# A change to a kernel

A Trainium2 kernel in raw Bass. Each change is traced through the code before it is run; then its result is given, and at the end why.

## The inputs

From the reference program:

~~~python
D_MODEL = 1024
BATCH = 1
SEQ = 512
DEPTH = 1
DEC_BATCH = 8
DEC_SEQ = 4
PAST_LEN = 1024
PAGE_SIZE = 128
D_A = D_MODEL // 2
G_A = 4
C_G = D_A // G_A
CHUNK = 128
HEAD_DIM = 64
H_G = 8
GROUPS = ((128, 1), (512, 4), (2048, 16))
N_GROUPS = 3
N_HEADS_B = H_G * N_GROUPS
D_QKV = N_HEADS_B * HEAD_DIM
D_B_OUT = H_G * HEAD_DIM
N_KEYS = 129
SUB_BLOCK = 128
ROT_DIM = HEAD_DIM // 4
ROPE_THETA = 500000.0
D_FF = 4 * D_MODEL
D_PLE = 256
D_IN = 2 * D_A + 3 * D_QKV + 2 * D_MODEL
EPS = 1e-6
NEG = -1e30
kernel_name = "gated_gmlp_dilated_attn_decoder_step"
_drawn_inputs = setup_inputs
def setup_inputs(seed: int = 0) -> dict:
    key = jax.random.key(seed)
    ks = jax.random.split(key, 32)
    f32 = jnp.float32
    def nrm(k, shape, scale=1.0):
        return jax.random.normal(k, shape, f32) * scale
    def gain(k, shape):
        return 1.0 + 0.05 * jax.random.normal(k, shape, f32)
    out = {
        "x_prompt": nrm(ks[0], (BATCH, SEQ, D_MODEL)),
        "x_sample": nrm(ks[1], (DEC_BATCH, DEC_SEQ, D_MODEL)),
        "p_prompt": nrm(ks[2], (DEPTH, BATCH, SEQ, D_PLE)),
        "p_sample": nrm(ks[3], (DEPTH, DEC_BATCH, DEC_SEQ, D_PLE)),
        "cache_kv_w128": nrm(ks[4], (DEPTH, DEC_BATCH, 2, min(GROUPS[0][0], PAST_LEN), H_G, HEAD_DIM)),
        "cache_kv_w512": nrm(ks[5], (DEPTH, DEC_BATCH, 2, min(GROUPS[1][0], PAST_LEN), H_G, HEAD_DIM)),
        "cache_kv_w2048": nrm(ks[6], (DEPTH, DEC_BATCH, 2, min(GROUPS[2][0], PAST_LEN), H_G, HEAD_DIM)),
        "g_mix": gain(ks[7], (DEPTH, D_MODEL)),
        "w_in": nrm(ks[8], (DEPTH, D_MODEL, D_IN), D_MODEL ** -0.5),
        "g_v": gain(ks[9], (DEPTH, D_A)),
        "w_s": nrm(ks[10], (DEPTH, G_A, CHUNK, CHUNK), CHUNK ** -0.5),
        "b_s": 1.0 + 0.1 * nrm(ks[11], (DEPTH, G_A, CHUNK)),
        "g_q": gain(ks[12], (DEPTH, HEAD_DIM)),
        "g_k": gain(ks[13], (DEPTH, HEAD_DIM)),
        "w_oa": nrm(ks[14], (DEPTH, D_A, D_MODEL), D_A ** -0.5),
        "w_ob": nrm(ks[15], (DEPTH, D_B_OUT, D_MODEL), D_B_OUT ** -0.5),
        "w_o": nrm(ks[16], (DEPTH, D_MODEL, D_MODEL), D_MODEL ** -0.5),
        "g_ffn": gain(ks[17], (DEPTH, D_MODEL)),
        "w_ff1": nrm(ks[18], (DEPTH, D_MODEL, D_FF), D_MODEL ** -0.5),
        "w_ff2": nrm(ks[19], (DEPTH, D_FF, D_MODEL), D_FF ** -0.5),
        "g_ple": gain(ks[20], (DEPTH, D_MODEL)),
        "w_ple_gate": nrm(ks[21], (DEPTH, D_MODEL, D_MODEL), D_MODEL ** -0.5),
        "w_ple_proj": nrm(ks[22], (DEPTH, D_PLE, D_MODEL), D_PLE ** -0.5),
    }
    return out
def setup_inputs(seed=0):
    import zlib
    import numpy as np
    out = dict(_drawn_inputs(seed))
    spreads = {}
    factors = {'g_q': 8.0, 'g_ple': 23.658}
    for name, (base, spread) in spreads.items():
        noise = np.random.default_rng([zlib.crc32(name.encode()), seed]).standard_normal(out[name].shape)
        drawn = base * np.exp(spread * noise) if base else spread * noise
        out[name] = __import__('jax').numpy.asarray(drawn.astype(out[name].dtype))
    for name, factor in factors.items():
        out[name] = (out[name] * factor).astype(out[name].dtype)
    return out
~~~

## The kernel

This version passes the check below. Parts that the changes do not touch are left out, as marked.

~~~python
import numpy as np
import concourse.bass as bass
from concourse import mybir
from contextlib import ExitStack
F32, F32R, BF16 = mybir.dt.float32, mybir.dt.float32r, mybir.dt.bfloat16
ALU, ACT, AX = mybir.AluOpType, mybir.ActivationFunctionType, mybir.AxisListType
D, SEQ, NB, T = 1024, 512, 8, 4
NS = NB * T
NT = SEQ + NS
HALF = NT // 2
H, HD, NG = 8, 64, 3
WIN = (128, 512, 1024)
QKV = H * NG * HD
DA, DPLE, DFF = 512, 256, 4096
KD = D // 128
HP = 2 * KD + 1
EPS, SCALE = 1e-6, HD ** -0.5
GELU_A, GELU_B = 0.044715, 0.7978845608028654
# ... lines 19 to 29 left out
UNITS = []
# ... lines 31 to 109 left out
    _, kind, _, _, sub = UNITS[s]
    return sub == 0 and (kind in NATURAL or kind == "oa")
def stores_heads(u):
    _, kind, g, _, sub = UNITS[u]
# ... lines 114 to 141 left out
VALUES_END = CH_SLOT[CH_LAST["values", NG - 1]]
def kind_count(n):
    return sum(1 for c in CHUNKS[:n + 1] if c[0] == CHUNKS[n][0])
# ... lines 145 to 151 stand in the diff
    n = 0
    order = []
    for s in range(SLOTS):
# ... lines 155 to 210 left out
STEPS = {s: small_steps(s) for s in range(SLOTS)}
def build(nc, t):
    ctx = ExitStack()
    with ctx:
        base = (nc.sbuf_base + 31) // 32 * 32
        A_H = 0
        A_W = A_H + 2 * KD * NT * 4
# ... lines 218 to 220 left out
        A_V = A_QK1 + KD * NT * 4
        A_O = A_V + KD * NT * 4
# ... lines 223 to 225 left out
        A_R = A_F + 4096 + 8192
        A_S = A_R + RING * 4096
        ends = [0]
        def sb(name, shape, dt, at):
            size = int(np.prod(shape[1:])) * (2 if dt == BF16 else 4)
            ends[0] = max(ends[0], at + size)
            return nc.alloc_sbuf_tensor_at(name, shape, dt, offset=base + at)
        h_hi = sb("h_hi", [128, KD, NT], F32R, A_H)
        h_lo = sb("h_lo", [128, KD, NT], F32R, A_H + KD * NT * 4)
        w_raw = sb("w_raw", [128, 2, 1024], F32, A_W)
        w_hi = sb("w_hi", [128, 2, 2048], F32R, A_W + 8192)
        w_lo = sb("w_lo", [128, 2, 2048], F32R, A_W + 8192 + 16384)
# ... lines 238 to 255 left out
        O_blk = sb("O_blk", [128, 4, H, 66], F32, A_O)
        O2 = sb("O2", [128, 4, H, 66], F32, A_O)
        O0 = sb("O0", [128, 4, H, 66], F32, A_O + OB)
        O1 = sb("O1", [128, 4, H, 66], F32, A_O + 2 * OB)
        b_nat = sb("b_nat", [128, 4, H * HD], F32, A_O + 2 * OB)
        ws_nat = sb("ws_nat", [128, 4, 128], F32, A_O)
        ws_tril = sb("ws_tril", [128, 4, 128], F32, A_O + 2048)
        thb = sb("thb", [128, KD, NT], F32, A_O)
        rb = sb("rb", [128, NT], F32, A_O + 2 * NT * 4)
        ss = sb("ss", [128, NT], F32, A_O + 3 * NT * 4)
        sqf = sb("sqf", [128, 2, NT], F32, A_O + 4 * NT * 4)
        xT = sb("xT", [128, KD, NT], F32, A_X)
# ... lines 268 to 275 stand in the diff
        xn = sb("xn", [128, 4, D], F32, A_R)
        xs = sb("xs", [NS, D], F32, A_R + 16384)
        pT_hi = sb("pT_hi", [128, 2, NT], F32R, A_R)
# ... lines 279 to 281 left out
        at = A_S
        Qb = sb("Qb", [128, 512], F32, at); at += 2048
        acc = sb("acc", [128, 2, 512], F32, at); at += 4096
        sc = sb("sc", [128, 33, H], F32, at); at += 33 * H * 4
        sm = sb("sm", [128, 8, H], F32, at); at += 8 * H * 4
        vn = sb("vn", [128, 512], F32, at); at += 2048
        vas = vn[NG * NS:128]
        Sn = sb("Sn", [NS, 256], F32, at); at += 1024
        A_K = at
        identb = sb("identb", [128, 128], BF16, A_K)
        masks = sb("masks", [128, 5, 128], BF16, A_K + 256)
        ident = sb("ident", [128, 128], F32, A_K + 1792)
# ... lines 294 to 302 left out
        ones = sb("ones", [128, 128], F32, A_K + 2304)
# ... lines 304 to 306 left out
        gcol = sb("gcol", [128, 3, KD], F32, A_K + 3968)
        mhalf = sb("mhalf", [128, 32], F32, A_K + 4064)
        st = sb("st", [128, 2, 32], F32, A_K + 4192)
# ... lines 310 to 324 left out
        gm = pb("gm", [128, 4, 512])
        psT = pb("psT", [128, 2, 512])
        psSO = pb("psSO", [128, 2, 512])
        psS, psO = psSO[:, 0], psSO[:, 1]
        def sem(name):
            return ctx.enter_context(nc.semaphore(name))
        w_landed = [[sem(f"w_landed{x}{hh}") for hh in range(2)] for x in range(3)]
        w_hi_done, w_lo_done = sem("w_hi_done"), sem("w_lo_done")
        unit_ready, unit_out, z_used = sem("unit_ready"), sem("unit_out"), sem("z_used")
        gain_scaled = sem("gain_scaled")
        act_sums = sem("act_sums")
        sq_ready, ssq_ready, rstd_ready = sem("sq_ready"), sem("ssq_ready"), sem("rstd_ready")
        lo_rows = sem("lo_rows")
        fin_ready = sem("fin_ready")
        fin_stored = [sem("fin_stored0"), sem("fin_stored1"), sem("heads_stored")]
        gelu_arg, gelu_tanh = sem("gelu_arg"), sem("gelu_tanh")
        v_stored = [[sem(f"v_stored{g}_{i}") for i in range(2)] for g in range(NG)]
        vn_stored, v_residues = [sem(f"vn_stored{g}") for g in range(NG)], [sem(f"v_residues{i}") for i in range(2)]
        t_ready, t_out, s_ready, max_ready = sem("t_ready"), sem("t_out"), sem("s_ready"), sem("max_ready")
        mask_written = sem("mask_written")
        exp_done, pv_ready, o_out = sem("exp_done"), sem("pv_ready"), sem("o_out")
        o_moved = sem("o_moved")
        chunk_landed = [sem(f"chunk_landed{r}") for r in range(RING)]
        late_landed = [sem(f"late_landed{r}") for r in range(RING)]
        q_landed, keys_used, values_used = sem("q_landed"), sem("keys_used"), sem("values_used")
        cache_copied = sem("cache_copied")
        MERGED = {UNIT["ob", m]: m for m in range(KD)}
        smp_masked, smp_exp, smp_den = sem("smp_masked"), sem("smp_exp"), sem("smp_den")
        top_row, top_all, top_exp, den_all, acc_ready = sem("top_row"), sem("top_all"), sem("top_exp"), sem("den_all"), sem("acc_ready")
        va_sq, va_rstd, va_done, va_stored = sem("va_sq"), sem("va_rstd"), sem("va_done"), sem("va_stored")
# ... lines 355 to 361 stand in the diff
        x2_in, p_in = sem("x2_in"), sem("p_in")
        x_gained, xc_summed, xc_hi_done, xc_lo_done = sem("x_gained"), sem("xc_summed"), sem("xc_hi_done"), sem("xc_lo_done")
        w_summed, part_out = sem("w_summed"), sem("part_out")
        half_ready, half_z, half_x = sem("half_ready"), sem("half_z"), sem("half_x")
        xsq, ss_done, hid_hi, hid_lo = sem("xsq"), sem("ss_done"), sem("hid_hi"), sem("hid_lo")
        n_sum, n_ms, n_pow, n_diag, gate_tanh = (sem("n_sum"), sem("n_ms"), sem("n_pow"), sem("n_diag"), sem("gate_tanh"))
        zeroed, y_nat, y_stored = sem("zeroed"), sem("y_nat"), sem("y_stored")
        dve_step, pool_step, act_step = sem("dve_step"), sem("pool_step"), sem("act_step")
        def wview(p, hh, j=None):
            if j is not None:
                if p < 4:
                    w, r0, c0 = t["w_ff1"], 0, j * 1024 + p * 256
                    v = w.rearrange("(k p) n -> p k n", p=128)
                else:
                    v = t["w_ff2"].rearrange("(k p) n -> p k n", p=128)
                    r0, c0 = j * 8, (p - 4) * 256
                return v[:, r0 + 4 * hh:r0 + 4 * hh + 4, c0:c0 + 256]
            if p >= P_PG:
                kind, g, i = "pg", 0, p - P_PG
            else:
                kind, g, i = PANELS[p]
            name, c0 = {"k": ("w_in", 2 * DA + QKV + g * 512 + i * 256), "q": ("w_in", 2 * DA + g * 512 + i * 256),
                        "v": ("w_in", 2 * DA + 2 * QKV + g * 512 + i * 256), "va": ("w_in", DA + i * 256), "u": ("w_in", i * 256),
                        "ga": ("w_in", 2 * DA + 3 * QKV + i * 256), "gb": ("w_in", 2 * DA + 3 * QKV + D + i * 256),
                        "oa": ("w_oa", i * 512), "ob": ("w_ob", i * 512), "wo": ("w_o", i * 256),
                        "pj": ("w_ple_proj", 0), "pg": ("w_ple_gate", i * 256)}[kind]
            n = COLS.get(kind, 256)
            nk = 1024 // n
            return t[name].rearrange("(k p) n -> p k n", p=128)[:, hh * nk:(hh + 1) * nk, c0:c0 + n]
        CONSTS, CONSTS2 = 16 * 9, 16 * 4
        def bc(ap, axis, n):
            v = ap.unsqueeze(axis)
            shape = list(v.shape)
            shape[axis] = n
            return v.broadcast_to(shape)
# ... lines 397 to 433 left out
        def s_bank(j):
            return gm[:, 3] if score_bank(j) else psS[:]
        def mask_of(j):
            g, _, pair = PIECES[j]
            return bc(masks[:, 2 + g], 1, 4) if g else bc(masks[:, 2:4], 1, 2) if pair else masks[:, 0:4]
        def x_bank(a, half):
            if a in (0, 3):
                return psT[:, half]
            if a == 1:
                return (psS, psO)[half][:]
            return gm[:, 2 + half]
        def raw(p, hh):
            return (w_raw[:, hh].rearrange("p (k n) -> p k n", k=4), w_more[hh], x_gain[hh][:, :, 0:256])[raw_set(p)]
        def w_pair(hi, n):
            return hi[:, n % 4 // 2, n % 2 * 1024:n % 2 * 1024 + 1024]
        def block_of(flat, m):
            return flat.rearrange("p (k n) -> p k n", k=4)[:, :, 128 * m:128 * m + 128]
        def banks(u):
            return (gm[:, 0:2], gm[:, 2:4], psT, psSO)[bank_pair(u)]
        block = ctx.enter_context(nc.Block())
        @block.sync
        def _(sp):
            def load_panel(p):
                q = raw_before(p)
                j = (p - P_FF) // FF_PANELS if P_FF <= p < P_PG else None
                for hh in range(2):
                    if q is not None:
                        sp.wait_ge(w_lo_done, SPLITS[q] + (4 - hh if seven(q) else hh + 1))
                    if raw_set(p) == 1 and raw_loads(p) == 1:
                        sp.wait_ge(unit_ready, PANEL_START[ff_panel(0, 2)])
                    if raw_set(p) == 2:
                        sp.wait_ge(xc_summed, 4)
                    nk = 1024 // (256 if p >= P_FF else COLS.get(PANELS[p][0], 256))
                    dst = raw(p, hh) if p >= P_FF else w_raw[:, hh].rearrange("p (k n) -> p k n", k=nk)
                    sp.dma_start(dst, wview((p - P_FF) % FF_PANELS if j is not None else p, hh, j)).then_inc(w_landed[raw_set(p)][hh], 16)
# ... lines 469 to 478 left out
            def load_queries(g):
                wait_heads(sp, "q", g)
                if g:
                    sp.wait_ge(keys_used, kind_count(CH_LAST["keys", g - 1]))
                src = q_rows[g].rearrange("(b t) f -> b t f", t=T)
                for tt in range(T):
# ... lines 485 to 491 stand in the diff
            for dst, name in ((identb, "c_identb"), (cs, "c_rot"), (masks, "c_masks"), (tril, "c_tril"), (kmask, "c_kmask")):
                sp.dma_start(dst[:], t[name]).then_inc(const_in, 16)
            for dst, name in ((gq_b, "g_q"), (gk_b, "g_k")):
                sp.dma_start(dst[:], t[name].partition_broadcast(128)).then_inc(const_in, 16)
            for s in range(SLOTS):
                p, kind, g, i, sub = UNITS[s]
                if sub == 0 and p + 1 < len(PANELS) and s != 54:
                    load_panel(p + 1)
                if s == 52:
                    load_panel(p + 2)
                if s == 0:
                    for i, name in ((1, "g_ffn"), (2, "g_ple")):
                        sp.dma_start(gcol[:, i], t[name].rearrange("(k p) -> p k", p=128),
                                     allow_slow_non_contiguous=True).then_inc(const_in, 16)
                if s == 4:
                    sp.wait_ge(h_lo_done, KD + 1)
# ... lines 508 to 536 left out
                if s == 59:
                    sp.dma_start(gv_b[:], t["g_v"].partition_broadcast(128)).then_inc(const2_in, 16)
                    sp.dma_start(bs_b[:], t["b_s"].partition_broadcast(128)).then_inc(const2_in, 16)
                if s == 86:
                    sp.wait_ge(values_used, kind_count(NCH - 1))
                    sp.dma_start(xn[:], t["x_prompt"].rearrange("(b p) d -> p b d", p=128)).then_inc(x2_in, 16)
                    sp.dma_start(xs[:], t["x_sample"]).then_inc(x2_in, 16)
# ... lines 544 to 549 left out
            for m0, m1 in ((0, 4), (4, 7), (7, 8)):
                cols = slice(128 * m0, 128 * m1)
# ... lines 552 to 566 left out
        def _(act):
# ... lines 568 to 620 left out
            def square_heads(u, rows, at, src, heads, r):
# ... lines 622 to 625 left out
                for x in range(heads):
                    last = nc.scalar.activation(sq[rows, r, HD * x:HD * x + HD], src[:, HD * x:HD * x + HD], ACT.Square,
                                                scale=HD ** -0.5, accum_out=st[at, a, c + x:c + x + 1])
                last.then_inc(act_sums, 1)
            def evacuate(u):
                p, kind, g, i, sub = UNITS[u]
                act.wait_ge(unit_ready, u + 1)
                if kind in NATURAL:
                    rows = 128 if sub < 2 else NS
# ... lines 635 to 655 left out
                elif kind == "v":
# ... lines 657 to 666 left out
                    cols = slice(256 * i, 256 * i + 256)
# ... lines 668 to 703 left out
            def gelu_tanh_of(u):
# ... lines 705 to 707 left out
                rows, n = (128, NT) if kind == "u" else (128, 512) if sub < 2 else (NS, 256)
                nc.scalar.activation(sq[0:rows, r, 0:n], sq[0:rows, r, 0:n], ACT.Tanh, scale=GELU_B).then_inc(gelu_tanh, 1)
            def square_samples(u):
# ... lines 711 to 715 left out
                nc.scalar.activation(sq[0:NS, r, 0:256], z[0:NS, r, 0:256], ACT.Square,
                                     scale=GELU_A ** 0.5 if UNITS[u][1] == "va" else HD ** -0.5).then_inc(sq_ready, 1)
# ... lines 718 to 730 left out
            def take_transposes(job):
# ... lines 732 to 735 left out
                if kind == "qk":
# ... lines 737 to 747 left out
                    if qk == "k":
                        act.wait_ge(fin_ready, kqn(u) + 1)
                        f = fin[:, sub]
                        cols = slice(256 * i, 256 * i + 256)
# ... lines 752 to 796 left out
                elif kind == "p":
                    k = job[1]
                    act.wait_ge(z_used, zc(UNIT["ob", 7]))
                    nc.scalar.copy(pT_hi[:, k, 0:SEQ], src).then_inc(h_hi_done, 1)
                    nc.scalar.copy(sqf[:, k, 0:SEQ], src).then_inc(t_out, 1)
                elif kind == "ps":
                    act.wait_ge(h_lo_done, HP + 2)
                    v = src[:, 0:2 * NS].rearrange("p (k n) -> p k n", k=2)
                    nc.scalar.copy(pT_hi[:, :, SEQ:NT], v).then_inc(h_hi_done, 1)
                    nc.scalar.copy(sqf[:, 0, 0:2 * NS].rearrange("p (k n) -> p k n", k=2), v).then_inc(t_out, 1)
            def take_output(j):
# ... lines 808 to 818 left out
                nc.scalar.copy(dst, psO[:, 0:W * n].rearrange("p (a d) -> p a d", d=W)).then_inc(o_out, 1)
            def store_sample_heads(u):
# ... lines 821 to 823 left out
                cols = slice(256 * i, 256 * i + 256)
                dst = t[f"kvs{g}"][:, 0, WIN[g] - T:WIN[g], cols] if qk == "k" else q_rows[g, :, cols]
                act.dma_start(dst, fs).then_inc(fin_stored[2], 16)
            def square_tile(a):
                rows = 128 if a < 4 else NS
                act.wait_ge(x_tile_in[a], 16)
                src = xn[:, a] if a < 4 else xs[:]
# ... lines 831 to 858 stand in the diff
            for s in range(SLOTS):
                p, kind, g, i, sub = UNITS[s]
                if s >= 1 and UNITS[s - 1][4] == 2 and UNITS[s - 1][1] in ("k", "q", "va"):
# ... lines 862 to 914 left out
                if s == 62:
# ... lines 916 to 919 left out
                    for a in range(5):
                        src = va[:, a] if a < 4 else vas
                        rows = slice(0, 128) if a < 4 else slice(NG * NS, 128)
# ... lines 923 to 964 left out
            def combined_hi(n):
                x, src, scale = ((2, 0, 1.0), (0, 1, 1.0), (1, 1, -1.0), (3, 1, 1.0))[n]
# ... lines 967 to 1018 left out
            for i in range(4):
# ... lines 1020 to 1022 left out
                for sub in range(2):
# ... lines 1024 to 1026 left out
                    if m == KD - 1:
                        for half in range(2):
                            act.wait_ge(half_z, half + 1)
                            cols = slice(half * HALF, (half + 1) * HALF)
                            nc.scalar.activation(z[:, r, cols], z[:, r, cols], ACT.Tanh, scale=0.5).then_inc(gate_tanh, 1)
                    else:
                        act.wait_ge(unit_out, u + 1)
                        nc.scalar.activation(z[:, r], z[:, r], ACT.Tanh, scale=0.5).then_inc(gate_tanh, 1)
# ... lines 1035 to 1038 left out
        def _(pe):
            def small_step(s, n):
                kind, what = STEPS[s][n]
                if kind == "transposes":
                    transposes(what)
                elif kind == "scores":
                    scores(what)
# ... lines 1046 to 1054 stand in the diff
                    norm_sum(1)
                if u == U_PG + 1 and g == 2:
                    norm_spread(1)
                if 0 < u < SLOTS and u != UNIT["wo", 0]:
                    n_steps = len(STEPS[u - 1])
                    for n in range(n_steps):
                        at = groups - 1 if STEPS[u - 1][n] == ("transposes", ("m1",)) else max(1, (n + 1) * groups // (n_steps + 1))
                        if at == g + 1:
                            small_step(u - 1, n)
            def panel_split(p, n, k):
# ... lines 1065 to 1070 stand in the diff
                if u >= 3:
# ... lines 1072 to 1080 stand in the diff
                            lh, ll = h_hi[:, k, tile], h_lo[:, k, tile]
                            out = gm[:, u % 3, n * x:n * x + n]
                        wh, wl = w_hi[:, r, k * n:k * n + n], w_lo[:, r, k * n:k * n + n]
                        if sub < 2:
# ... lines 1085 to 1087 left out
                        else:
                            if u == 2:
                                pe.wait_ge(h_lo_done, KD + 1)
                            both, out = hs[k // 4][:, k % 4], gm[0:2 * NS, u % 3, 0:n]
# ... lines 1092 to 1097 left out
            def block_unit(r, n, c0, nk, pair, rh, rl, k0=0, wait_k=None, u=0, split=None):
# ... lines 1099 to 1120 left out
            def unit(u):
# ... lines 1122 to 1124 left out
                else:
# ... lines 1126 to 1132 left out
                    elif kind in ("oa", "ob"):
                        k0 = 0 if kind == "oa" else 4
# ... lines 1135 to 1137 left out
                        last = block_unit(r, n, 128 * sub, 4, b2, x2_hi, x2_lo, k0, wk, u, split)
                    elif kind == "wo":
                        wk = (lambda k: (h_lo_done, KD + 1 + k + 1)) if (i, sub) == (0, 0) else None
                        last = block_unit(r, n, 128 * sub, KD, b2, h_hi, h_lo, 0, wk, u, split)
                    elif kind == "pj":
                        pe.wait_ge(h_lo_done, HP + 3)
                        last = block_unit(r, n, 128 * sub, 2, b2, pT_hi, pT_lo, split=split)
            def t_bank(job):
                n = TINDEX[job]
                if n >= 2:
# ... lines 1148 to 1154 stand in the diff
                    pe.wait_ge(h_lo_done, 4)
                    for k in range(KD):
                        last = nc.tensor.transpose(psS[:, NS * k:NS * k + NS], xs[:, 128 * k:128 * k + 128], ident[0:NS, 0:NS])
# ... lines 1158 to 1163 stand in the diff
                        last.then_inc(xt_ready, 1)
            def transposes(job):
                kind = job[0]
                out = t_bank(job)
                tr = nc.tensor.transpose
                if kind == "x":
                    k = job[1]
                    if k == 0:
                        pe.wait_ge(x2_in, 32)
                    for a in range(4):
                        last = tr(out[:, 128 * a:128 * a + 128], xn[:, a, 128 * k:128 * k + 128], ident[:])
                elif kind == "xs":
                    for k in range(KD):
                        last = tr(out[:, NS * k:NS * k + NS], xs[:, 128 * k:128 * k + 128], ident[0:NS, 0:NS])
                elif kind == "p":
# ... lines 1179 to 1236 left out
            def scores(job):
# ... lines 1238 to 1257 left out
                for at, qs, ks in blocks:
                    for jj in both:
                        hd = PIECES[jj][1]
                        rows, c = slice(64 * (hd % 2), 64 * (hd % 2) + 64), hd // 2
# ... lines 1262 to 1288 left out
            def norm_sum(n):
# ... lines 1290 to 1292 left out
                nc.tensor.matmul(psO[0:NS, 4:5], ss[:, SEQ:NT], ones[:, 0:1], start=True, stop=True).then_inc(n_sum, 1)
            def norm_spread(n):
                pe.wait_ge(n_diag, n + 1)
                nc.tensor.matmul(psS[:], ones[:], sqf[:, 0, 0:SEQ], start=True, stop=True)
                nc.tensor.matmul(psO[:, 0:NS], ones[0:NS, :], sqf[0:NS, 0, SEQ:NT], start=True, stop=True).then_inc(n_sum, 1)
            def y_transposes(m):
# ... lines 1299 to 1302 left out
                for a in range(4):
                    if m == KD - 1 and a % 2 == 0:
                        pe.wait_ge(half_x, a // 2 + 1)
                    nc.tensor.transpose(psT[:, n % 2, 128 * a:128 * a + 128], xT[:, m, 128 * a:128 * a + 128], ident[:])
                if m >= 1:
                    pe.wait_ge(y_nat, m)
                nc.tensor.transpose(psO[0:NS, 0:128], xT[:, m, SEQ:NT], ident[:]).then_inc(t_ready, 1)
            def busy(n):
# ... lines 1311 to 1326 stand in the diff
                        small_step(s - 1, n)
                unit(s)
                if s == UNIT["pj", 3]:
                    norm_sum(0)
            def weights_in(p):
                pe.wait_ge(w_hi_done, SPLITS[p] + 2)
                pe.wait_ge(w_lo_done, SPLITS[p] + 2)
# ... lines 1334 to 1343 left out
            def seven_products(p):
# ... lines 1345 to 1351 left out
                pe.wait_ge(w_lo_done, SPLITS[p] + 1)
                pair_free(u + 1)
                product(p, "p1", B, one, x11, True)
                pe.wait_ge(w_lo_done, SPLITS[p] + 2)
                pair_free(u)
                product(p, "p2", A, bd[0], x21, True)
                pe.wait_ge(w_lo_done, SPLITS[p] + 3)
# ... lines 1359 to 1361 left out
                pe.wait_ge(w_lo_done, SPLITS[p] + 4)
# ... lines 1363 to 1369 left out
            def early_and_late(p, early):
                j, u = (p - P_FF) // FF_PANELS, U_FF + 2 * (p - P_FF)
                r = PAIRS[p] // 2 % 2
                for k0, k1 in ((0, early), (early, KD)):
                    for sub in range(2):
                        if k0 == 0:
                            pair_free(u + sub)
                        for k in range(k0, k1):
                            if sub == 0:
                                if k % 4 == 0:
                                    pe.wait_ge(w_lo_done, SPLITS[p] + k // 4 + 1)
# ... lines 1381 to 1423 left out
        def _(dve):
# ... lines 1425 to 1430 left out
            def split_lo(pp, r):
                for hh in range(2):
                    dve.wait_ge(w_hi_done, pp * 2 + (hh + 1))
                    cols = slice(hh * 1024, hh * 1024 + 1024)
                    vec.tensor_tensor(w_lo[:, r, cols], w_raw[:, hh], w_hi[:, r, cols].bitcast(F32),
                                      ALU.subtract).then_inc(w_lo_done, 1)
            def half_lo(pp, hh):
                cols = slice(hh * 1024, hh * 1024 + 1024)
                dve.wait_ge(w_hi_done, pp * 2 + (hh + 1))
                vec.tensor_tensor(w_lo[:, pp % 2, cols], w_raw[:, hh], w_hi[:, pp % 2, cols].bitcast(F32),
                                  ALU.subtract).then_inc(w_lo_done, 1)
# ... lines 1442 to 1491 left out
            def combined_lo(n):
                x, src, scale = ((2, 0, 1.0), (0, 1, 1.0), (1, 1, -1.0), (3, 1, 1.0))[n]
# ... lines 1494 to 1505 left out
            def rotate_heads(u):
                _, qk, g, i, sub = UNITS[u]
                rows, nt = shape_kq(u)
# ... lines 1509 to 1519 left out
                f, at = heads_of(u), heads_rows(u)
# ... lines 1521 to 1535 left out
            def scale_heads(u):
                rows, nt = shape_kq(u)
# ... lines 1538 to 1554 left out
            def gelu_inner(u):
                rows, n = gelu_shape(u)
# ... lines 1557 to 1561 left out
            def gelu_outer(u):
                _, kind, g, i, sub = UNITS[u]
                rows, n = gelu_shape(u)
# ... lines 1565 to 1642 left out
            def norm_mean(n):
                dve.wait_ge(n_sum, 2 * n + 1)
                link(vec.tensor_scalar(st[:, 0, 16:20], psO[:, 0:4], 1.0 / D, EPS, ALU.mult, ALU.add))
                vec.tensor_scalar(st[0:NS, 0, 20:21], psO[0:NS, 4:5], 1.0 / D, EPS, ALU.mult, ALU.add).then_inc(n_ms, 1)
            def norm_diagonals(n):
# ... lines 1648 to 1650 left out
                vec.tensor_scalar(sqf[0:NS, 0, SEQ:NT], ident[0:NS, 0:NS], st[0:NS, 0, 20:21], None, ALU.mult).then_inc(n_diag, 1)
# ... lines 1652 to 1657 left out
            def gained_lo(n, m):
                dve.wait_ge(h_hi_done, 3 * KD + 3 + n * KD + m + 1)
                vec.scalar_tensor_tensor(out=h_lo[:, m], in0=xT[:, m], scalar=gcol[:, n + 1, m:m + 1], in1=h_hi[:, m].bitcast(F32),
                                         op0=ALU.mult, op1=ALU.subtract).then_inc(h_lo_done, 1)
# ... lines 1662 to 1666 left out
            def low_gates():
                wait_values(dve, 2)
                for gg in range(4):
                    dve.wait_ge(ab_hi, gg + 1)
# ... lines 1671 to 1706 stand in the diff
            for s in range(SLOTS):
                p, kind, g, i, sub = UNITS[s]
                tail = s >= 1 and UNITS[s - 1][1] in ("k", "q") and UNITS[s - 1][4] == 2
# ... lines 1710 to 1946 left out
            def finish_half(half):
                m, u = KD - 1, U_PG + KD - 1
                r = (zc(u) - 1) % 2
                cols = slice(half * HALF, (half + 1) * HALF)
                dve.wait_ge(half_ready, half + 1)
                vec.tensor_tensor(z[:, r, cols], banks(u)[:, half, 0:HALF], rb[:, cols], ALU.mult).then_inc(half_z, 1)
# ... lines 1953 to 1970 left out
            vec.tensor_copy(xs[:, 128 * KD - 128:128 * KD], psO[0:NS, 0:128]).then_inc(y_nat, 1)
        @block.gpsimd
        def _(pool):
            steps = [0]
            gp = nc.gpsimd
# ... lines 1976 to 1979 left out
            def inverse_root(ap):
                return gp.tensor_tensor(ap, ap, mhalf[0:ap.shape[0], 0:ap.shape[1]], ALU.pow)
            link(gp.memset(mhalf[:], -0.5))
            link(gp.memset(ones[:], 1.0))
            link(gp.memset(V[0][:, :, :, HD:HD + 1], 1.0))
            gp.memset(V[1][:, :, :, HD:HD + 1], 1.0).then_inc(zeroed, 1)
            for a in range(5):
                pool.wait_ge(x_sq, a + 1)
# ... lines 1988 to 1993 stand in the diff
                n = (WIN[2] - T) * 512 // 4
                pair, part = (x // 4, x % 4) if isinstance(x, int) else x
                src = t["cache2f"][bass.ds(pair, 1), T * 512 + part * n:T * 512 + (part + 1) * n].rearrange("o (x y) -> (o x) y", x=64)
# ... lines 1997 to 2012 left out
            def add_square(m, n):
                pool.wait_ge(xsq, n + 1)
                if m == 0:
# ... lines 2016 to 2018 left out
                    gp.tensor_copy(ss[:], sq[:, 0]).then_inc(ss_done, 1)
                else:
                    pool.wait_ge(ss_done, n)
                    gp.tensor_tensor(ss[:], ss[:], sq[:, m % 2], ALU.add).then_inc(ss_done, 1)
            def norm_inverse(n):
                pool.wait_ge(n_ms, n + 1)
                link(inverse_root(st[:, 0, 16:20]))
                inverse_root(st[0:NS, 0, 20:21]).then_inc(n_pow, 1)
            for s in range(SLOTS):
                p, kind, g, i, sub = UNITS[s]
                if s >= 1 and UNITS[s - 1][1] == "v" and UNITS[s - 1][4] == 2:
                    _, _, vg, vi, _ = UNITS[s - 1]
                    pool.wait_ge(unit_out, s)
                    cols = slice(256 * vi, 256 * vi + 256)
                    pool.dma_start(t[f"kvs{vg}"][:, 1, WIN[vg] - T:WIN[vg], cols],
                                   vn[NS * vg:NS * vg + NS, cols]).then_inc(vn_stored[vg], 16)
                if kind in ("k", "q"):
                    at, nt = (slice(0, 128), 2) if sub < 2 else (slice(NS, 2 * NS), 1)
# ... lines 2037 to 2043 left out
                    gp.tensor_tensor(v, v, mhalf[at, 0:4 * nt], ALU.pow).then_inc(rstd_ready, 1)
# ... lines 2045 to 2090 left out
def constants():
# ... lines 2092 to 2095 left out
    before = np.where(k >= q, zero, no)
# ... lines 2097 to 2111 left out
    half = HD // 8
    inv = (np.float32(500000.0) ** (-np.arange(half, dtype=np.float32) * np.float32(2.0) / np.float32(2 * half))).astype(np.float32)
    rot = np.zeros((128, 5, 2, 16), np.float32)
    for a in range(5):
        rows = np.arange(128)
# ... lines 2117 to 2139 left out
    for name, shape in _OUTS:
# ... lines 2141 to 2165 left out
~~~

## The check

Each version is built for the chip and then run in the instruction-level simulator with its race detector on. The run must end, and the outputs must be finite and agree with the reference within bounds. A version can fail by a data race, a semaphore race, a deadlock, NaN or inf, wrong values, a read of memory that it has not written, or a refusal by the build. The simulator fills memory that was never written with NaN and refuses most reads of bytes that still belong to an earlier tile.

## Change 1, to the kernel above

~~~diff
--- before.py
+++ after.py
@@ -145,7 +145,7 @@
 SLOTS = U_FF
 COPY_AT = [s for s in range(0, 96, 3) if s not in (48, 51, 54, 57)] + [97, 99, 100, 102]
 V_BACK = {35: (1, 0), 39: (1, 1), 53: (2, 0), 57: (2, 1)}
-X_STEPS = {10: (2,), 13: (3,), 14: (4,)}
+X_STEPS = {(0, 7): 1, (0, 13): 2, (1, 5): 3, (1, 11): 4}
 TJOBS = {}
 TINDEX = {}
 def _plan_tjobs():
@@ -268,8 +268,7 @@
         fin = sb("fin", [128, 2, 512], F32, A_F)
         prob = sb("prob", [128, 2, 512], F32, A_F + 4096)
         PT = sb("PT", [128, 2, 512], F32, A_F + 8192)
-        gx_b = sb("gx_b", [128, D], F32, A_O)
-        g_row = sb("g_row", [1, D], F32, A_O + 8192)
+        xg = sb("xg", [128, KD, NS], F32, A_O)
         junk = sb("junk", [128, D], F32, A_O + 4096)
         tha = sb("tha", [128, 4, NT], F32, A_F)
         kv = sb("kv", [128, RING, 2, 512], F32, A_R)
@@ -355,7 +354,8 @@
         mix_done, ab_hi, ab_lo = sem("mix_done"), sem("ab_hi"), sem("ab_lo")
         al_arg, al_exp, b_ready = sem("al_arg"), sem("al_exp"), sem("b_ready")
         ws_in, ws_done, ws_rows = sem("ws_in"), sem("ws_done"), sem("ws_rows")
-        ident_in, g_row_in, g_spread, gx_done, x_tile_in = sem("ident_in"), sem("g_row_in"), sem("g_spread"), sem("gx_done"), [sem(f"x_tile_in{a}") for a in range(5)]
+        ident_in, gain_in, xg_done, x_tile_in = sem("ident_in"), sem("gain_in"), sem("xg_done"), [sem(f"x_tile_in{a}") for a in range(5)]
+        x_late, hi_block, lo_block, w0_part = sem("x_late"), sem("hi_block"), sem("lo_block"), sem("w0_part")
         const_in, const2_in, x_sq, x_rstd, x_scaled = sem("const_in"), sem("const2_in"), sem("x_sq"), sem("x_rstd"), sem("x_scaled")
         xt_ready = sem("xt_ready")
         h_hi_done, h_lo_done = sem("h_hi_done"), sem("h_lo_done")
@@ -485,7 +485,7 @@
                     sp.dma_start(Qb[tt:128:T], bc(src[:, tt], 1, 4)).then_inc(q_landed, 16)
             for a in range(2):
                 sp.dma_start(xn[:, a], t["x_prompt"][128 * a:128 * a + 128]).then_inc(x_tile_in[a], 16)
-            load_panel(0)
+                sp.dma_start(w_raw[:, a].rearrange("p (k n) -> p k n", k=4), wview(0, a)).then_inc(w_landed[0][a], 16)
             for a in range(2, 4):
                 sp.dma_start(xn[:, a], t["x_prompt"][128 * a:128 * a + 128]).then_inc(x_tile_in[a], 16)
             sp.dma_start(xs[:], t["x_sample"]).then_inc(x_tile_in[4], 16)
@@ -831,28 +831,31 @@
                 nc.scalar.activation(junk[0:rows], src, ACT.Square, accum_out=st[0:rows, 0, a:a + 1]).then_inc(x_sq, 1)
                 act.wait_ge(x_sq, a + 1)
             def tile_hi(a):
-                for half in range(2):
+                if a == 0:
+                    act.wait_ge(gain_in, 16)
+                for k in range(KD):
+                    half = k // 4
                     act.wait_ge(xt_ready, 2 * a + half + 1)
-                    nc.scalar.copy(h_hi[:, 4 * half:4 * half + 4, 128 * a:128 * a + 128],
-                                   x_bank(a, half).rearrange("p (k n) -> p k n", k=4)).then_inc(h_hi_done, 1)
+                    nc.scalar.activation(h_hi[:, k, 128 * a:128 * a + 128], x_bank(a, half)[:, 128 * (k % 4):128 * (k % 4) + 128], ACT.Copy,
+                                         scale=gcol[:, 0, k:k + 1]).then_inc(h_hi_done if k % 4 == 3 else hi_block, 1)
             def first_hi(hh):
                 act.wait_ge(w_landed[0][hh], 16)
                 nc.scalar.copy(w_hi[:, 0, hh * 1024:(hh + 1) * 1024], w_raw[:, hh]).then_inc(w_hi_done, 1)
-            act.dma_start(g_row[:], t["g_mix"].partition_broadcast(1)).then_inc(g_row_in, 16)
             act.dma_start(ident[:], t["c_ident"]).then_inc(ident_in, 16)
+            act.dma_start(gcol[:, 0], t["g_mix"].rearrange("(k p) -> p k", p=128), allow_slow_non_contiguous=True).then_inc(gain_in, 16)
             square_tile(0)
-            square_tile(1)
             first_hi(0)
             tile_hi(0)
             first_hi(1)
+            square_tile(1)
+            square_tile(2)
             tile_hi(1)
-            square_tile(2)
             square_tile(3)
             square_tile(4)
             tile_hi(2)
             tile_hi(3)
-            act.wait_ge(xt_ready, 9)
-            v = psS[:, 0:KD * NS].rearrange("p (k n) -> p k n", k=KD)
+            act.wait_ge(xg_done, 1)
+            v = xg[:]
             for x in range(2):
                 nc.scalar.copy(hs[x][:, :, 0:NS], v[:, 4 * x:4 * x + 4]).then_inc(h_hi_done, 1)
             nc.scalar.copy(h_hi[:, :, SEQ:NT], v).then_inc(h_hi_done, KD - 2)
@@ -1046,9 +1049,8 @@
                 else:
                     values(what)
             def between(u, g, groups):
-                if u == 0 and g in X_STEPS:
-                    for a in X_STEPS[g]:
-                        x_transposes(a)
+                if (u, g) in X_STEPS:
+                    x_transposes(X_STEPS[u, g])
                 if u == U_FF and g == 1:
                     norm_spread(0)
                 if u == U_PG and g == 4:
@@ -1065,6 +1067,17 @@
                 if k * n % 1024 == 0:
                     pe.wait_ge(w_hi_done, 2 * p + k * n // 1024 + 1)
                     pe.wait_ge(w_lo_done, 2 * p + k * n // 1024 + 1)
+            def first_blocks(k):
+                if k % 2 == 0:
+                    pe.wait_ge(w_hi_done, k // 4 + 1)
+                    if k % 4 == 0:
+                        pe.wait_ge(w0_part, k // 4 + 1)
+                    else:
+                        pe.wait_ge(w_lo_done, k // 4 + 1)
+                if k % 4 == 3:
+                    pe.wait_ge(h_lo_done, k // 4 + 1)
+                else:
+                    pe.wait_ge(lo_block, k // 4 * 3 + k % 4 + 1)
             def natural_unit(u):
                 p, kind, g, i, sub = UNITS[u]
                 r, n = p % 2, 256
@@ -1072,9 +1085,11 @@
                     pe.wait_ge(unit_out, u - 2)
                 for x in range(2 if sub < 2 else 1):
                     for k in range(KD):
-                        if u < 2 and k % 4 == 0:
+                        if u == x == 0:
+                            first_blocks(k)
+                        elif u < 2 and k % 4 == 0:
                             pe.wait_ge(h_lo_done, 4 * u + 2 * x + k // 4 + 1)
-                        if sub == 0 and x == 0:
+                        if u and sub == 0 and x == 0:
                             panel_split(p, n, k)
                         if sub < 2:
                             tile = slice(128 * (2 * sub + x), 128 * (2 * sub + x) + 128)
@@ -1148,7 +1163,8 @@
                     pe.wait_ge(t_out, n - 1)
                 return psT[:, n % 2]
             def x_transposes(a):
-                pe.wait_ge(x_scaled, a + 1)
+                if a >= 2:
+                    pe.wait_ge(x_late, a - 1)
                 if a == 3:
                     pe.wait_ge(h_lo_done, 2)
                 if a == 4:
@@ -1158,6 +1174,8 @@
                     last.then_inc(xt_ready, 1)
                 else:
                     for half in range(2):
+                        if a < 2:
+                            pe.wait_ge(x_scaled, 2 * a + half + 1)
                         for k in range(4):
                             c = 128 * (4 * half + k)
                             last = nc.tensor.transpose(x_bank(a, half)[:, 128 * k:128 * k + 128], xn[:, a, c:c + 128], ident[:])
@@ -1311,16 +1329,9 @@
                 for _ in range(n):
                     nc.tensor.matmul(gm[:, 3, 0:128], ones[:], ones[:], start=True, stop=True)
             pe.wait_ge(zeroed, 1)
-            busy(4)
-            pe.wait_ge(g_row_in, 16)
-            for half in range(2):
-                nc.tensor.matmul(gm[:, half, :], ones[0:1], g_row[:, 512 * half:512 * half + 512], start=True, stop=True).then_inc(g_spread, 1)
-            busy(7)
+            busy(9)
             pe.wait_ge(ident_in, 16)
             x_transposes(0)
-            busy(2)
-            x_transposes(1)
-            pe.wait_ge(gx_done, 2)
             for s in range(SLOTS):
                 if s == UNIT["wo", 0]:
                     for n in range(len(STEPS[s - 1])):
@@ -1671,36 +1682,43 @@
                     dve.wait_ge(mix_done, gg + 2)
                     vec.tensor_tensor(x2_lo[:, gg], uT[:, gg], x2_hi[:, gg].bitcast(F32), ALU.subtract).then_inc(ab_lo, 1)
             def scale_tile(a):
-                rows = 128 if a < 4 else NS
-                v = xn[:, a] if a < 4 else xs[:]
                 dve.wait_ge(x_rstd, a + 1)
-                vec.scalar_tensor_tensor(out=v, in0=v, scalar=st[0:rows, 0, a:a + 1], in1=gx_b[0:rows], op0=ALU.mult,
-                                         op1=ALU.mult).then_inc(x_scaled, 1)
-            def tile_half_lo(a, half):
-                dve.wait_ge(h_hi_done, 2 * a + half + 1)
-                at = (slice(None), slice(4 * half, 4 * half + 4), slice(128 * a, 128 * a + 128))
-                vec.tensor_tensor(h_lo[at], x_bank(a, half).rearrange("p (k n) -> p k n", k=4), h_hi[at].bitcast(F32),
-                                  ALU.subtract).then_inc(h_lo_done, 1)
-            def tile_lo(a):
                 for half in range(2):
-                    tile_half_lo(a, half)
-            for half in range(2):
-                dve.wait_ge(g_spread, half + 1)
-                vec.tensor_copy(gx_b[:, 512 * half:512 * half + 512], gm[:, half, :]).then_inc(gx_done, 1)
-            dve.wait_ge(gx_done, 2)
+                    v = xn[:, a, 512 * half:512 * half + 512]
+                    vec.tensor_scalar(v, v, st[:, 0, a:a + 1], None, ALU.mult).then_inc(x_scaled, 1)
+            def tile_lo(a, k0, k1):
+                for k in range(k0, k1):
+                    half = k // 4
+                    if k % 4 == 3:
+                        dve.wait_ge(h_hi_done, 2 * a + half + 1)
+                    else:
+                        dve.wait_ge(hi_block, 3 * (2 * a + half) + k % 4 + 1)
+                    at = (slice(None), k, slice(128 * a, 128 * a + 128))
+                    vec.scalar_tensor_tensor(out=h_lo[at], in0=x_bank(a, half)[:, 128 * (k % 4):128 * (k % 4) + 128],
+                                             scalar=gcol[:, 0, k:k + 1], in1=h_hi[at].bitcast(F32), op0=ALU.mult,
+                                             op1=ALU.subtract).then_inc(h_lo_done if k % 4 == 3 else lo_block, 1)
+            def first_lo(hh, y):
+                cols = slice(hh * 1024 + 512 * y, hh * 1024 + 512 * y + 512)
+                dve.wait_ge(w_hi_done, hh + 1)
+                vec.tensor_tensor(w_lo[:, 0, cols], w_raw[:, hh, 512 * y:512 * y + 512], w_hi[:, 0, cols].bitcast(F32),
+                                  ALU.subtract).then_inc(w_lo_done if y else w0_part, 1)
             scale_tile(0)
+            first_lo(0, 0)
+            dve.wait_ge(gain_in, 16)
+            tile_lo(0, 0, 2)
+            first_lo(0, 1)
+            tile_lo(0, 2, 6)
+            first_lo(1, 0)
+            tile_lo(0, 6, 8)
+            first_lo(1, 1)
             scale_tile(1)
-            for half in range(2):
-                tile_half_lo(0, half)
-                half_lo(0, half)
-            tile_lo(1)
-            scale_tile(2)
-            scale_tile(3)
-            scale_tile(4)
-            tile_lo(2)
-            tile_lo(3)
+            tile_lo(1, 0, KD)
+            tile_lo(2, 0, KD)
+            tile_lo(3, 0, KD)
+            dve.wait_ge(xt_ready, 9)
+            vec.tensor_tensor(xg[:], psS[:, 0:KD * NS].rearrange("p (k n) -> p k n", k=KD), bc(gcol[:, 0], 2, NS), ALU.mult).then_inc(xg_done, 1)
             dve.wait_ge(h_hi_done, 2 * KD)
-            v = psS[:, 0:KD * NS].rearrange("p (k n) -> p k n", k=KD)
+            v = xg[:]
             for x in range(2):
                 link(vec.tensor_tensor(hs[x][:, :, NS:2 * NS], v[:, 4 * x:4 * x + 4], hs[x][:, :, 0:NS].bitcast(F32), ALU.subtract))
             vec.tensor_tensor(h_lo[:, :, SEQ:NT], v, h_hi[:, :, SEQ:NT].bitcast(F32), ALU.subtract).then_inc(h_lo_done, 1)
@@ -1988,6 +2006,10 @@
                 v = st[0:128 if a < 4 else NS, 0, a:a + 1]
                 link(gp.tensor_scalar(v, v, 1.0 / D, EPS, ALU.mult, ALU.add))
                 inverse_root(v).then_inc(x_rstd, 1)
+                if a >= 2:
+                    pool.wait_ge(x_rstd, a + 1)
+                    x = xn[:, a] if a < 4 else xs[:]
+                    gp.tensor_tensor(x, x, v.broadcast_to([v.shape[0], D]), ALU.mult).then_inc(x_late, 1)
             pool.wait_ge(const_in, CONSTS)
             gp.tensor_scalar(gq_b[:], gq_b[:], SCALE, None, ALU.mult).then_inc(gain_scaled, 1)
             def copy_window(x):
~~~

### Trace

1. The diff, hunk by hunk.
 - `X_STEPS` now has keys (unit, group): tile 1 at (0,7), 2 at (0,13), 3 at (1,5), 4 at (1,11).
 - `gx_b` and `g_row` go; `xg` [128,8,32] F32 (1024 bytes) stands at `A_O`, and `junk` stays at `A_O + 4096`.
 - `g_row_in`, `g_spread`, `gx_done` go; `gain_in`, `xg_done`, `x_late`, `hi_block`, `lo_block`, `w0_part` come.
 - SP interleaves the two halves of panel 0 with tiles 0 and 1.
 - ACT loads `gcol[:, 0]`, and `tile_hi` becomes eight scaled block copies. Squares are reordered, and the sample copies read `xg`.
 - PE gets `between` with tuple keys, `first_blocks`, new waits in `x_transposes` and a shorter preamble.
 - DVE scales only tiles 0 and 1 by halves, splits by block and writes `xg`.
 - Pool scales tiles 2, 3 and `xs`.

2. Removed names. Do waits survive on `g_spread`, `gx_done` or `g_row_in`? The PE wait for `gx_done, 2` guarded `gm[:,0:2]` from unit 0. Its matmuls into those banks are removed with it. Every printed use has gone. `x_scaled` formerly reached 5 and now reaches 4; the printed waits ask at most 2*1+1+1 = 4. Omitted lines are not judged.

3. Panel 0 load. `w_raw[:, a].rearrange("p (k n) -> p k n", k=4)` is 4 by 256, matching `wview(0, a)`. Each `w_landed[0][a]` gets 16, as `first_hi` expects. No earlier reader exists.

4. Gain column. `act.dma_start(gcol[:, 0], ...)` increments `gain_in` by 16. ACT waits before tile 0, and DVE executes `dve.wait_ge(gain_in, 16)` before `tile_lo(0, 0, 2)`. SP later writes only `gcol[:, 1]` and `[:, 2]`. The bytes are 8*4 per partition at a disjoint offset. Every new reader is covered.

5. Start-up by counts. ACT: `square_tile(0)` gives `x_sq` 1. Pool gives `x_rstd` 1. DVE `scale_tile(0)` gives `x_scaled` 1, 2. PE `x_transposes(0)` waits 1 then 2, writes psT banks 0 and 1, and gives `xt_ready` 1, 2. ACT `first_hi(0)` depends only on the DMA. Then `tile_hi(0)` waits 1 for k 0..3 and 2 for k 4..7, incrementing `hi_block` for k 0,1,2,4,5,6 and `h_hi_done` for 3 and 7.

6. DVE against this. `first_lo(0,0)` needs `w_hi_done` 1, given before `tile_hi(0)`. Blocks 0,1 wait `hi_block` 1,2; block 2 waits 3; block 3 waits `h_hi_done` 1; blocks 4,5 wait 3*1+0+1 = 4 and 5. `first_lo(1,0)` waits `w_hi_done` 2. ACT reaches that after all of `tile_hi(0)`, which needs no DVE result beyond the scaling. Blocks 6,7 wait `hi_block` 6 and `h_hi_done` 2. No loop of waits forms.

7. `first_blocks` on PE. k=0: `w_hi_done` 1, `w0_part` 1, `lo_block` 1. k=2: `w_lo_done` 1 and `lo_block` 3. k=3: `h_lo_done` 1. k=4: `w_hi_done` 2, `w0_part` 2, `lo_block` 4. k=6: `w_lo_done` 2, `lo_block` 6. k=7: `h_lo_done` 2. A `w0_part` covers 512 columns, which is k blocks 0,1 or 4,5 at n=256. The weights and activations match block for block, so skipping `panel_split` loses nothing.

8. Tile 1. At (0,7) PE is still in x=0 whether groups count from 0 or 1. It waits `x_scaled` 3,4, which DVE gives after `first_lo(1,1)`. DVE needs ACT's `square_tile(1)` through Pool. At x=1, k=0, PE waits `h_lo_done` 3, supplied by `tile_lo(1, 0, KD)`. The count stands for k=3, with k 0..2 issued earlier on DVE. VectorE is strict FIFO and the next op starts after the pipe empties, so they have finished by then.

9. Tiles 2 to 4. Pool: a=2 waits `x_sq` 3, and ACT runs `square_tile(2)` before `tile_hi(1)`. Pool waits its own `x_rstd` before multiplying, which satisfies the Trainium skill's GPSIMD rule on reading an earlier Pool result. `x_late` becomes 1,2,3; PE waits a-1 = 1,2,3. `v.broadcast_to([v.shape[0], D])` is 128 by 1024 or 32 by 1024, all in SBUF. ACT's squares of those tiles are ordered by `x_sq`. Tile 2 is needed at unit 1, x=0 (`h_lo_done` 5) and transposed at (0,13); tile 3 is needed at unit 1, x=1 (7) and transposed at (1,5). Tile 4 is transposed at (1,11), and unit 2 waits 9.

10. Bank reuse. Tile 3 rewrites psT after `h_lo_done` 2, when both readers of tile 0 have ended. Tile 4 writes psS after 4. Tile 2 uses gm banks 2 and 3; unit 2 writes gm[:,2] only after `KD + 1` = 9. Units 0 and 1 write gm 0 and 1. Can a small step in unit 1 claim psT, or wait on DVE before (1,11)? It would be one of `STEPS[0]`. `small_steps` is left out, so the contents are unseen; a head transpose that early would need unit 0 already evacuated and rotated, which is implausible.

11. Two readers of one bank. ACT reads block 1 of `x_bank(a, half)` while DVE, released by `hi_block`, reads block 0 of the same bank. The old code released DVE per bank. The Trainium skill's PSUM page says ACT-read with DVE-read in one bank × quadrant raises `PSUM_COLLISION` on silicon. Nothing orders the pair. The check, however, is the simulator's race detector; both accesses are reads, so bytes are not at stake, and no printed line shows whether read-read bank overlap is reported. This remains the real risk.

12. Samples. DVE waits `xt_ready` 9 (8 + 1), multiplies psS by `bc(gcol[:, 0], 2, NS)` of [128,8,32], one PSUM input, and gives `xg_done`. ACT copies: `h_hi_done` 8 + 2 + 6 = 16 = `2 * KD`, then DVE subtracts. `h_lo_done` reaches 9. `xg` at bytes 0..1023 of `A_O` misses `junk` at 4096. SP's slot 4 wait for `KD + 1` follows its last read.

13. Operands and values. `scalar_tensor_tensor` takes PSUM in0, SBUF in1 and an SBUF pointer scalar; that is legal. ACT `Copy` with a `[128,1]` scale matches the engine's stated operands. Row scale before transposing and gain per partition after gives x·rstd·g, and hi and lo use the same product. In-place `tensor_scalar` reads and writes identical addresses. `V` memsets and `ones` are untouched.

14. Weighing. Counts, values and reuse all close on printed lines. The riskiest new access is DVE's block read beside ACT's in one bank; its data are closed by the `hi_block` wait, its bank overlap by nothing. Second comes the unseen `STEPS[0]`. Forecast: the version passes, with a bank conflict report as the main alternative.

Verdict before the run: it passes the check (chance of passing: 66 in 100).

### Result

The version failed with a data race.

~~~text
PsumBankConflict: PSUM bank conflict (core 0): DVE READ(psT) and the earlier Activation READ(psT) both use PSUM bank 4, partitions 0-31, and nothing orders them: the earlier instruction is Activation instruction #8 and engine DVE is only synchronized with Activation instructions through #5.
Prior Instruction I-857 : ACT Activation wait:S[xt_ready]>=1 out=[dt.float32r@h_hi_49_set+1632:[[4352, 128], [1, 128]]] in=[dt.float32@psT_set+384:[[1024, 128], [1, 128]], 0, dt.float32@gcol_129_set+3:[[24, 128], [1, 1]], 0] func=ActivationFunctionType.Copy  update:S[h_hi_done]++1
Current Instruction I-12034 : DVE TensorScalarPtr wait:S[hi_block]>=1 out=[dt.float32r@h_lo_50_set:[[4352, 128], [1, 128]]] in=[dt.float32@psT_set:[[1024, 128], [1, 128]], dt.float32@gcol_129_set:[[24, 128], [1, 1]], dt.float32@h_hi_49_set:[[4352, 128], [1, 128]]] op0=AluOpType.mult reverse0=False op1=AluOpType.subtract reverse1=False apply_transpose=False is_tensor_scalar_addr=False is_scalar_tensor_tensor=True is_tensor_tensor_scan=False negate_second_output=False  update:S[lo_block]++1
~~~

## Trying a fix

Step 11 found this fault. PSUM bank 4 is `psT[:, 0]`: DVE's block 0 read waits only for `hi_block` 1, which covers ACT through #5, while ACT #8 reads block 3 there. DVE must await `h_hi_done` for the whole bank; every tile needs this.

~~~diff
--- before.py
+++ after.py
@@ -356,5 +356,5 @@
         ws_in, ws_done, ws_rows = sem("ws_in"), sem("ws_done"), sem("ws_rows")
         ident_in, gain_in, xg_done, x_tile_in = sem("ident_in"), sem("gain_in"), sem("xg_done"), [sem(f"x_tile_in{a}") for a in range(5)]
-        x_late, hi_block, lo_block, w0_part = sem("x_late"), sem("hi_block"), sem("lo_block"), sem("w0_part")
+        x_late, lo_block, w0_part = sem("x_late"), sem("lo_block"), sem("w0_part")
         const_in, const2_in, x_sq, x_rstd, x_scaled = sem("const_in"), sem("const2_in"), sem("x_sq"), sem("x_rstd"), sem("x_scaled")
         xt_ready = sem("xt_ready")
@@ -837,6 +837,8 @@
                     half = k // 4
                     act.wait_ge(xt_ready, 2 * a + half + 1)
-                    nc.scalar.activation(h_hi[:, k, 128 * a:128 * a + 128], x_bank(a, half)[:, 128 * (k % 4):128 * (k % 4) + 128], ACT.Copy,
-                                         scale=gcol[:, 0, k:k + 1]).then_inc(h_hi_done if k % 4 == 3 else hi_block, 1)
+                    last = nc.scalar.activation(h_hi[:, k, 128 * a:128 * a + 128], x_bank(a, half)[:, 128 * (k % 4):128 * (k % 4) + 128], ACT.Copy,
+                                                scale=gcol[:, 0, k:k + 1])
+                    if k % 4 == 3:
+                        last.then_inc(h_hi_done, 1)
             def first_hi(hh):
                 act.wait_ge(w_landed[0][hh], 16)
@@ -1690,8 +1692,5 @@
                 for k in range(k0, k1):
                     half = k // 4
-                    if k % 4 == 3:
-                        dve.wait_ge(h_hi_done, 2 * a + half + 1)
-                    else:
-                        dve.wait_ge(hi_block, 3 * (2 * a + half) + k % 4 + 1)
+                    dve.wait_ge(h_hi_done, 2 * a + half + 1)
                     at = (slice(None), k, slice(128 * a, 128 * a + 128))
                     vec.scalar_tensor_tensor(out=h_lo[at], in0=x_bank(a, half)[:, 128 * (k % 4):128 * (k % 4) + 128],
~~~

DVE now starts on a bank only after ACT's fourth block there, and ACT's next reads use the other bank. No new loop forms: `tile_hi(0)` needs only `x_scaled` 1 and 2, which DVE gives first. `h_hi_done` keeps its counts, and `lo_block` still releases PE by block. A second fault could hide in left-out lines, such as a wait on `x_scaled` 5 or the contents of `STEPS[0]`; neither seems likely. Chance of passing: 84 in 100.

The patched version passed the check.

The run confirms that waiting on `h_hi_done` for the whole bank removes the conflict; the patched version was not run on a chip. It cures the fault for all four tiles and gives up DVE's overlap with ACT's later blocks of the same bank. In the forecast, "needs only `x_scaled` 1 and 2" is true of DVE's signals alone: `tile_hi(0)` also waits `gain_in` 16 and `xt_ready`.

## Why change 1 failed

The rule goes by bank and quadrant, not by column, and it counts reads against reads. It comes from the PSUM page of the Trainium skill.

The kernel before the change copied a whole bank in one ACT instruction, and DVE waited `h_hi_done` for that bank.

A run on a chip could go wrong wherever the two reads overlap in time: the skill page reports that ScalarE-read with VectorE-read then raises `PSUM_COLLISION` and mostly returns wrong data. This kernel on a chip was not run.

The trace in hindsight. Step 11 found the conflict, naming ACT's block 1 where the message names block 3, and discounted it before calling it the real risk: "both accesses are reads, so bytes are not at stake, and no printed line shows whether read-read bank overlap is reported."

In the first half both accesses are indeed reads, but for a chip it is false that bytes are not at stake: the PSUM page it cited says colliding readers mostly get wrong data. The second half is true of the printed lines, but it gave no ground for expecting a pass, since the page's rule counts reads against reads. Steps 5 and 6 had already set out the increments and waits that leave the reads unordered. Step 14 repeats that the overlap is closed "by nothing" and still forecasts a pass.

Step 8 gives a weak reason. It concludes that blocks 0 to 2 "have finished by then" because the pipe empties, yet the Vector engine page says the DRAIN is not a data-visibility fence. The message does not fault the conclusion itself. The patched version still lets PE wait only for the increment of block 3 (and of block 7) of tile 1, and no printed wait counts the `lo_block` increments of that tile. It passed the simulator, which settles nothing about the chip.

To carry over. When a per-bank handoff between two of TensorE, ScalarE and VectorE is split into per-block signals, check that every two accesses by different engines to one PSUM bank × quadrant are still ordered, even where both only read disjoint columns.
